# A change to a kernel

A Trainium2 kernel in Tile. Each change is traced through the code before it is run; then its result is given, and at the end why.

## The inputs

From the reference program:

~~~python
D_MODEL = 1024
BATCH = 1
SEQ = 256
DEPTH = 2
CTX_LEN = 256
GRID_W = 64
Q_BLOCK = 128
ROPE_THETA = 10000.0
NORM_EPS = 1e-6
HY_WIDTH = D_MODEL // 4
HY_SHORT = 3
HY_EMB = 33
HY_FILTER_HIDDEN = 64
HY_FAST_DECAY = 0.3
HY_SLOW_DECAY = 1.5
HY_DECAY_TARGET = 1e-2
DIFF_HEADS = 4
DIFF_WIDTH = D_MODEL // 4
DIFF_V_DIM = DIFF_WIDTH // DIFF_HEADS
DIFF_QK_DIM = DIFF_V_DIM // 2
GQA_HEAD_DIM = 64
GQA_WIDTH = D_MODEL // 2
GQA_HEADS = GQA_WIDTH // GQA_HEAD_DIM
GQA_KV_HEADS = GQA_HEADS // 4
GQA_REP = GQA_HEADS // GQA_KV_HEADS
MIX_WIDTH = HY_WIDTH + DIFF_WIDTH + GQA_WIDTH
OFF_DQ = 3 * HY_WIDTH
OFF_DK = OFF_DQ + 2 * DIFF_HEADS * DIFF_QK_DIM
OFF_DV = OFF_DK + 2 * DIFF_HEADS * DIFF_QK_DIM
OFF_GQ = OFF_DV + DIFF_WIDTH
OFF_GK = OFF_GQ + GQA_WIDTH
OFF_GV = OFF_GK + GQA_KV_HEADS * GQA_HEAD_DIM
IN_COLS = OFF_GV + GQA_KV_HEADS * GQA_HEAD_DIM
IN_SPLITS = [OFF_DQ, OFF_DK, OFF_DV, OFF_GQ, OFF_GK, OFF_GV]
D_FF = 256 * math.ceil(8 * D_MODEL / 3 / 256)
~~~

The reference program's inputs, by name, type and shape:

~~~text
x: float32 [1, 256, 1024]
c: float32 [1, 1024]
ctx: float32 [1, 256, 1024]
c_ctx: float32 [1024]
w_ada: float32 [2, 1024, 6144]
b_ada: float32 [2, 6144]
g_mix: float32 [2, 1024]
g_ffn: float32 [2, 1024]
w_in: float32 [2, 1024, 2304]
w_out: float32 [2, 1024, 1024]
hy_conv_w: float32 [2, 3, 768]
hy_conv_b: float32 [2, 768]
hy_w1: float32 [2, 33, 64]
hy_b1: float32 [2, 64]
hy_w2: float32 [2, 64, 64]
hy_b2: float32 [2, 64]
hy_w3: float32 [2, 64, 512]
hy_freq: float32 [2, 64]
hy_skip: float32 [2, 256]
diff_lq1: float32 [2, 32]
diff_lk1: float32 [2, 32]
diff_lq2: float32 [2, 32]
diff_lk2: float32 [2, 32]
diff_subln: float32 [2, 64]
gqa_qnorm: float32 [2, 64]
gqa_knorm: float32 [2, 64]
ffn_wg: float32 [1, 1024, 2816]
ffn_wu: float32 [1, 1024, 2816]
ffn_wd: float32 [1, 2816, 1024]
moe_router: float32 [1, 1024, 8]
moe_wg: float32 [1, 8, 1024, 3584]
moe_wu: float32 [1, 8, 1024, 3584]
moe_wd: float32 [1, 8, 3584, 1024]
g_final: float32 [1024]
~~~

## The kernel

This version passes the check below. Parts that the changes do not touch are left out, as marked.

~~~python
import math
from contextlib import ExitStack
import numpy as np
import concourse.bass as bass
import concourse.tile as tile
from concourse import mybir
from concourse._compat import with_exitstack
F32 = mybir.dt.float32
F32R = mybir.dt.float32r
I32 = mybir.dt.int32
AF = mybir.ActivationFunctionType
OP = mybir.AluOpType
AX = mybir.AxisListType
PSUM = bass.MemoryType.PSUM
D = 1024
KC = D // 128
SEQ = 256
DEPTH = 2
HY = 256
DFF = 2816
NE = 8
DFFE = 3584
EPS = 1e-6
DH, DQK, DV = 4, 32, 64
GH, GKV, GD = 8, 2, 64
OFF_DQ, OFF_DK, OFF_DV, OFF_GQ, OFF_GK = 768, 1024, 1280, 1536, 2048
R_CW, R_CB, R_SKIP, R_SUB, R_B1, R_B2, R_FREQ, R_GM, R_GF, R_BA = 0, 18, 24, 26, 27, 28, 29, 30, 38, 46
R_ALL = 94
MAGIC = 12582912.0
TWO_PI_HI = 6.28125
TWO_PI_MID = float(np.float32(2 * math.pi - 6.28125))
TWO_PI_LO = float(np.float32(2 * math.pi - 6.28125 - np.float64(np.float32(2 * math.pi - 6.28125))))
PI_SAFE = 3.1415925
CAPS = [192, 160, 96, 96, 64, 64, 64, 32]
COLS = [(0, 0, 0, "B"), (128, 1, 0, "B"), (256, 0, 128, "A"), (320, 4, 0, "A"), (384, 5, 0, "A"), (448, 6, 0, "A"),
# ... lines 36 to 41 stand in the diff
def trunk(ctx: ExitStack, tc: tile.TileContext, I, out, dbg=None):
    nc = tc.nc
    V, S, G, PE = nc.vector, nc.scalar, nc.gpsimd, nc.tensor
    def show(name, ap):
        if dbg is not None and name in dbg:
            nc.sync.dma_start(dbg[name], ap)
    def show4(name, aps):
        if dbg is not None and name in dbg:
            for t, ap in enumerate(aps):
                nc.sync.dma_start(dbg[name][:, t], ap)
    dr = ctx.enter_context(tc.tile_pool(name="spill", bufs=1, space=bass.MemoryType.DRAM))
    kq = ctx.enter_context(tc.tile_pool(name="keep", bufs=1))
    pa = ExitStack()
    kp = pa.enter_context(tc.tile_pool(name="consts", bufs=1))
    psum = pa.enter_context(tc.tile_pool(name="psum", bufs=2, space=PSUM))
    def bank(group, dt=F32):
        return psum.tile([128, 512], dt, name="ps" + group, tag=group, bufs=4 if group == "a" else 2)
    def run(g):
        for _ in g:
            pass
    def merge(*streams):
        done = [0] * len(streams)
        while True:
            left = [(done[j] / n, j) for j, (_, n) in enumerate(streams) if done[j] < n]
# ... lines 66 to 75 left out
    def fr(ap):
        return ap.bitcast(F32)
# ... lines 78 to 84 left out
    identr = kq.tile([128, 128], F32R, name="identr")
    V.tensor_copy(identr, kc1[:, 0:128])
# ... lines 87 to 91 left out
    for i in range(DEPTH):
        rT.append(kp.tile([128, 128], F32, name=f"rT{i}"))
# ... lines 94 to 100 left out
    def head_params():
        nc.sync.dma_start(vecs, I["p_vecs"].rearrange("(o l) c -> o l c", o=1).to_broadcast([128, 2, 256]))
        nc.sync.dma_start(rope, I["k_rope"].rearrange("(t p) c -> p t c", p=128))
        for i in range(DEPTH):
            V.tensor_scalar(vecs[:, i, 0:64], vecs[:, i, 0:64], -GD ** -0.5, None, op0=OP.mult)
            gn.append(vecs[:, i, 0:128].rearrange("p (a d) -> p a d", a=2))
            lam.append(kp.tile([128, 1], F32, name=f"lam{i}"))
            ls = kp.tile([128, 2], F32, name="ls", bufs=2)
            for j in range(2):
                a, b = [vecs[:, i, 128 + 64 * j + 32 * m:160 + 64 * j + 32 * m] for m in range(2)]
                V.scalar_tensor_tensor(a, a, 1.0, b, op0=OP.mult, op1=OP.mult, accum_out=ls[:, j:j + 1])
            S.activation(ls, ls, AF.Exp)
            V.tensor_sub(lam[i], ls[:, 0:1], ls[:, 1:2])
            V.tensor_scalar(lam[i], lam[i], 0.8 - 0.6 * math.exp(-0.3 * i), -1.0, op0=OP.add, op1=OP.mult)
    C4 = [kp.tile([128, 2, 2, 256], F32R, name=f"c4{j}") for j in range(2)]
    Hf = [None, None]
    def filters():
        with tc.tile_pool(name="flt", bufs=1) as fp:
# ... lines 119 to 125 left out
            for i in range(DEPTH):
                o = slice(64 * i, 64 * i + 64)
# ... lines 128 to 132 left out
            for j in range(4):
# ... lines 134 to 136 left out
                S.activation(t[:, 0], raw, AF.Copy)
                G.tensor_sub(t[:, 1], raw, fr(t[:, 0]))
                dft.append(t)
                yield
            a = feat
            for w, r in ((w1.rearrange("k l n -> k (l n)"), R_B1), (w2, R_B2)):
# ... lines 143 to 146 left out
                V.tensor_scalar(y, ps[:, 0:256], rT[0][:, r:r + 1], rT[0][:, R_FREQ:R_FREQ + 1], op0=OP.add,
                                op1=OP.mult)
                V.tensor_scalar(k, y, 1.0 / (2 * math.pi), MAGIC, op0=OP.mult, op1=OP.add)
                G.tensor_scalar(k, k, MAGIC, None, op0=OP.subtract)
                for cc in (TWO_PI_HI, TWO_PI_MID, TWO_PI_LO):
                    V.scalar_tensor_tensor(y, k, -cc, y, op0=OP.mult, op1=OP.add)
# ... lines 153 to 156 left out
            for i in range(DEPTH):
                o = slice(64 * i, 64 * i + 64)
                hd = []
                for t in range(2):
                    ps = bank("s")
                    PE.matmul(ps, a[o, 128 * t:128 * t + 128], w3[o], start=True, stop=True)
                    hd.append(fp.tile([128, 512], F32, name="hd", tag="hd", bufs=2))
# ... lines 164 to 166 left out
                for j in range(2):
                    hs = fp.tile([128, 2, 256], F32, name="hs", tag="hs", bufs=2)
                    for t in range(2):
                        if j == 0:
                            G.tensor_add(hs[:, t], hd[t][:, 0:256], hd[t][:, 256:512])
                        else:
                            G.tensor_sub(hs[:, t], hd[t][:, 256:512], hd[t][:, 0:256])
                    hh = fp.tile([128, 2, 256], F32R, name="hh", tag="hh")
                    hl = fp.tile([128, 2, 256], F32R, name="hl", tag="hl")
                    S.activation(hh, hs, AF.Copy)
                    V.tensor_sub(hl, hs, fr(hh))
# ... lines 178 to 181 left out
                    for kt in range(2):
                        sl = slice(128 * kt, 128 * kt + 128)
                        for th in range(2):
                            mm3(ps[:, 256 * kt:256 * kt + 256], (cm[:, 0, th, sl], cm[:, 1, th, sl]),
                                (hh[:, th], hl[:, th]), th == 0, th == 1)
                    S.activation(hf.rearrange("p a b -> p (a b)"), ps, AF.Copy, scale=1.0 / 256)
# ... lines 188 to 190 left out
    wk = pa.enter_context(tc.tile_pool(name="wk", bufs=2))
    up = pa.enter_context(tc.tile_pool(name="up", bufs=1))
    def wraw(src, a, b, pool=None, bufs=3):
        raw = (pool or wp).tile([128, a, b], F32, name="raw", tag="raw", bufs=bufs)
        nc.sync.dma_start(raw, src)
        return raw
    def wload(src, a, b, raw=None):
        raw = wraw(src, a, b) if raw is None else raw
        hi = wp.tile([128, a, b], F32R, name="whi", tag="whi")
        lo = wp.tile([128, a, b], F32R, name="wlo", tag="wlo")
        S.activation(hi, raw, AF.Copy)
        V.tensor_sub(lo, raw, fr(hi))
        return hi, lo
    def rows_k(w, c0, n, k0=0, k1=KC):
        return w[128 * k0:128 * k1, c0:c0 + n].rearrange("(k p) n -> p k n", p=128)
    def mm3(ps, l, r, first, last):
        PE.matmul(ps, l[0], r[0], start=first, stop=False)
        PE.matmul(ps, l[0], r[1], start=False, stop=False)
        PE.matmul(ps, l[1], r[0], start=False, stop=last)
    held, ada_tag = {}, ["t"]
    def ada_part(i, v, *pool, hbs=(0, 1)):
        if (i, v) not in held:
            held[i, v] = wk.tile([128, D], F32, name="adp", tag="adp", bufs=2)
        adp = held[i, v]
        for hb in hbs:
            ps = bank(ada_tag[0])
            for kh in range(4):
                raw = wraw(rows_k(I["w_ada"][i], D * v + 512 * hb, 512, 2 * kh, 2 * kh + 2), 2, 512, *pool)
# ... lines 219 to 222 left out
                if kh == 3:
                    S.activation(adp[:, 512 * hb:512 * hb + 512], ps, AF.Copy)
                yield
    def ada_cols(i, v, r=None, *pool, hbs=(0, 1)):
# ... lines 227 to 237 left out
        V.tensor_add(col, ps[:, 2 * k0:2 * k1].rearrange("p (k s) -> p k s", s=2), b[:, :, None].to_broadcast(sh))
        if r is not None:
            g = rT[i][:, r + k0:r + k1]
            V.scalar_tensor_tensor(col, col, 1.0, g[:, :, None].to_broadcast(sh), op0=OP.add, op1=OP.mult)
        yield
    cols = {}
    def ada_rows(i, v, dst):
        adp = held.pop((i, v))
        S.dma_start(adp[2:3], I["b_ada"][i:i + 1, D * v:D * v + D])
        for hb in range(2):
            sl = slice(512 * hb, 512 * hb + 512)
            for s, d in enumerate(dst):
                ps = bank("t")
                PE.matmul(ps, sel[:, 2 + 128 * s:130 + 128 * s], adp[:, sl], start=True, stop=True)
                S.activation(d[:, sl], ps, AF.Copy)
    def ada_sum(i, v, n, then, *args):
        acc = [wk.tile([128, D], F32, name="acc", tag="aTl" if s else "aTh") for s in range(n)]
        for k in range(KC):
            for hb in range(2):
                sl = slice(512 * hb, 512 * hb + 512)
                raw = wk.tile([128, 512], F32, name="raw", tag="t2k", bufs=4)
                c0 = D * v + 512 * hb
                nc.sync.dma_start(raw, I["w_ada"][i, 128 * k:128 * k + 128, c0:c0 + 512])
                for s, a in enumerate(acc):
                    c = cst[:, k, s:s + 1]
                    if k == 0:
                        S.activation(a[:, sl], raw, AF.Copy, scale=c)
                    else:
                        V.scalar_tensor_tensor(a[:, sl], raw, c, a[:, sl], op0=OP.mult, op1=OP.add)
                yield
        then(i, v, acc, *args)
        yield
    def sum_cols(i, v, acc, ones, r=None):
        n = len(acc)
        ps = bank("t")
        for k in range(KC):
            for s in range(n):
                PE.matmul(ps[:, n * k + s:n * k + s + 1], acc[s][:, 128 * k:128 * k + 128], ones[:, 0:1], start=True,
# ... lines 276 to 279 left out
        V.tensor_add(cols[i, v], ps[:, 0:n * KC].rearrange("p (k s) -> p k s", s=n), b[:, :, None].to_broadcast(sh))
        if r is not None:
            g = rT[i][:, r:r + KC]
            V.scalar_tensor_tensor(cols[i, v], cols[i, v], 1.0, g[:, :, None].to_broadcast(sh), op0=OP.add, op1=OP.mult)
    def sum_rows(i, v, acc, ones, dst):
        for hb in range(2):
            sl = slice(512 * hb, 512 * hb + 512)
            row = wk.tile([1, 512], F32, name="brow", tag="t2k", bufs=4)
            S.dma_start(row, I["b_ada"][i:i + 1, D * v + 512 * hb:D * v + 512 * hb + 512])
            for a, d in zip(acc, dst):
                V.tensor_add(a[0:1, sl], a[0:1, sl], row)
                ps = bank("t")
                PE.matmul(ps, ones, a[:, sl], start=True, stop=True)
                S.activation(d[:, sl], ps, AF.Copy)
    def load_x(s):
        xs = [wk.tile([128, D], F32, name="xn", tag="aTl" if s else "aTh") for _ in range(2)]
# ... lines 296 to 298 left out
    def normed(H, s, xs=None):
        ss = wk.tile([128, 2, 2], F32, name="ss", tag="ss", bufs=2)
        rs = wk.tile([128, 2], F32, name="rs", tag="rs", bufs=2)
        if xs is None:
            srcs = H[2 * s:2 * s + 2]
            xs = [wk.tile([128, D], F32, name="xn", tag="aTl" if s else "aTh") for _ in range(2)]
        else:
            srcs = xs
        for hb in range(2):
            for t in range(2):
                sq = wk.tile([128, 512], F32, name="sq", tag="e", bufs=5)
                S.activation(sq, srcs[t][:, 512 * hb:512 * hb + 512], AF.Square, accum_out=ss[:, t, hb:hb + 1])
        V.tensor_add(rs, ss[:, :, 0], ss[:, :, 1])
        V.tensor_scalar(rs, rs, 1.0 / D, EPS, op0=OP.mult, op1=OP.add)
        G.tensor_tensor(rs, rs, nhalf[:, 0:2], op=OP.pow)
        for t in range(2):
            V.tensor_scalar(xs[t], srcs[t], rs[:, t:t + 1], None, op0=OP.mult)
# ... lines 316 to 323 left out
    def modulate(s, ps, k2, col_a, col_b, uh, ul):
        tk = slice(256 * s, 256 * s + 256)
        u = wk.tile([128, 2, 256], F32, name="u", tag="t2k", bufs=4)
        for kk in range(2):
            k = 2 * k2 + kk
            S.activation(u[:, kk], ps[:, 256 * kk:256 * kk + 256], AF.Identity, bias=col_b[:, k, s:s + 1],
                         scale=col_a[:, k, s:s + 1])
        V.tensor_copy(uh[:, 2 * k2:2 * k2 + 2, tk], u)
        V.tensor_sub(ul[:, 2 * k2:2 * k2 + 2, tk], u, fr(uh[:, 2 * k2:2 * k2 + 2, tk]))
    def norm_T(col_a, col_b, uh, ul, xss):
        for s, xs in enumerate(xss):
            for k2 in range(KC // 2):
                modulate(s, turn_x(xs, k2), k2, col_a, col_b, uh, ul)
    def xblock(u, w, c0, n, tiles, take, pst=None, done=0):
# ... lines 338 to 340 left out
        for k0 in range(done, KC, kc):
            hi, lo = wload(rows_k(w, c0, n, k0, k0 + kc), kc, n)
            for t, a, b in tiles:
                if k0 == 0:
                    pst[t] = bank("a")
                tk = slice(128 * t, 128 * t + 128)
# ... lines 347 to 365 left out
    def evac(dst, src):
        evac_n[0] += 1
        if evac_n[0] % 2:
            S.activation(dst, src, AF.Copy)
        else:
            V.tensor_copy(dst, src)
# ... lines 372 to 386 left out
        at = half_of("aTh")
# ... lines 388 to 403 left out
    def mixer(i, u, streams, pools, begun, first, extra):
# ... lines 405 to 408 left out
        def take_dqk(t, ps):
            isq = t < nq
            n = 16 if isq else 8
            src = ps[:, 0:32 * n].rearrange("p (m d) -> p m d", d=32)
            if t < 2:
                src = rope_apply(src, n, 16, cosd[:, t], sind[:, t], "rp")
            st = wk.tile([128, 16, 3, 32], F32R, name="st", tag="st", bufs=1)
            if isq:
                S.activation(st[:, 0:8, 0::2], src[:, 0:8, None, :].to_broadcast([128, 8, 2, 32]), AF.Copy,
                             scale=-DQK ** -0.5)
# ... lines 419 to 497 left out
        def head_norm(src, nh, t, j):
            sq = wk.tile([128, nh, GD], F32, name="hsq", tag="t2k", bufs=4)
            ss = wk.tile([128, nh], F32, name="hss", tag=f"hss{j}", bufs=2)
# ... lines 501 to 540 left out
        def short_conv(ct, ps, dst):
            r = rT[i]
            S.activation(dst, ps, AF.Identity, bias=r[:, R_CB + ct:R_CB + ct + 1],
                         scale=r[:, R_CW + 6 + ct:R_CW + 7 + ct])
# ... lines 545 to 577 left out
        qg.append(ap_.tile([128, GH, ntok], F32R, name="qg", tag="X1"))
# ... lines 579 to 665 left out
                    t = [wk.tile([128, streams, 256], F32, name="pt", tag="t2k", bufs=4) for _ in range(2)]
# ... lines 667 to 690 left out
        def diff_norm():
            on = wk.tile([128, 4, 256], F32, name="on", tag="st", bufs=1)
            for t in range(nq):
                p3 = od[:, t].rearrange("p (h d) -> p h d", d=64)
                sq = wk.tile([128, DH, 64], F32, name="dsq", tag="t2k", bufs=4)
                ss = wk.tile([128, DH], F32, name="dss", tag="dss", bufs=2)
# ... lines 697 to 719 left out
        for hb in range(2):
# ... lines 721 to 733 left out
    def residual(ps, t, hb, gate, H):
        sl = slice(512 * hb, 512 * hb + 512)
# ... lines 736 to 738 left out
    def dense_ffn(u, gate, H, ap_):
        FT = DFF // 128
        half = FT // 2
        for fh in range(2):
            hh = ap_.tile([128, half, 512], F32R, name="hh", tag="hh")
            hl = ap_.tile([128, half, 512], F32R, name="hl", tag="hl")
            for f0 in range(0, half, 2):
                nf = min(2, half - f0)
                c0 = 128 * (fh * half + f0)
                kc = 1024 // (128 * nf)
                pst = [(bank("a"), bank("a")) for _ in range(nf)]
                for k0 in range(0, KC, kc):
                    ws = [wload(rows_k(I[n][0], c0, 128 * nf, k0, k0 + kc), kc, 128 * nf)
                          for n in ("ffn_wg", "ffn_wu")]
                    for j in range(nf):
                        cs = slice(128 * j, 128 * j + 128)
# ... lines 755 to 759 left out
                for j in range(nf):
# ... lines 761 to 764 left out
                    S.activation(hh[:, f0 + j], sg, AF.Copy)
                    V.tensor_sub(hl[:, f0 + j], sg, fr(hh[:, f0 + j]))
            for hb in range(2):
                pst = [bank(g) for g in "stst"]
                for f0 in range(0, half, 2):
                    nf = min(2, half - f0)
                    r0 = 128 * (fh * half + f0)
                    hi, lo = wload(I["ffn_wd"][0][r0:r0 + 128 * nf, 512 * hb:512 * hb + 512]
                                   .rearrange("(k p) n -> p k n", p=128), nf, 512)
                    for t in range(4):
                        tk = slice(128 * t, 128 * t + 128)
# ... lines 776 to 779 left out
                for t in range(4):
                    residual(pst[t], t, hb, gate[t // 2], H)
# ... lines 782 to 785 left out
    def gates(i, v, n, pool):
        gts = [pool.tile([128, D], F32, name="gt", tag=f"gt{s}") for s in range(n)]
# ... lines 788 to 790 left out
    def begin():
        pst = {t: bank("a") for t in range(4)}
        def products(ts, ws):
            for t in ts:
                tk = slice(128 * t, 128 * t + 128)
# ... lines 796 to 799 left out
        with tc.tile_pool(name="start", bufs=1) as stp, tc.manual_schedule(
                engines={ET.PE, ET.Activation, ET.DVE, ET.SP}):
            def ada(v, hb):
                run(ada_cols(0, v, R_GM if v else None, stp, 8, hbs=(hb,)))
# ... lines 804 to 829 left out
    for i in range(DEPTH):
# ... lines 831 to 833 left out
        if H is None:
# ... lines 835 to 837 left out
        show(f"u{i}", fr(u[0]))
        with ExitStack() as mx:
            def pools(name):
                return mx.enter_context(tc.tile_pool(name=f"{name}{i}", bufs=1))
# ... lines 842 to 844 left out
        if H is None:
            hp = ctx.enter_context(tc.tile_pool(name="res", bufs=1, side="right"))
            H = []
            for j, nm in enumerate(("x", "ctx")):
                h = hp.tile([128, 2, D], F32, name="H", tag=f"H{j}")
                S.dma_start(h, I[nm].rearrange("o (t p) d -> p (o t) d", p=128))
                H += [h[:, 0], h[:, 1]]
        with tc.tile_pool(name=f"prj{i}", bufs=1) as gp:
# ... lines 853 to 855 left out
        if not last:
            u = new_u()
            norm_T(cols[i, 4], cols[i, 3], *u, [normed(H, s) for s in range(2)])
            with tc.tile_pool(name="ffn", bufs=1) as fp:
                gt = [fp.tile([128, D], F32, name="gt", tag=f"gt{s}") for s in range(n)]
                for v in (2, 5):
                    held[i + 1, v] = wk.tile([128, D], F32, name="adp", tag="adp", bufs=2)
                ones = fp.tile([128, 128], F32, name="ones")
                G.memset(ones, 1.0)
# ... lines 865 to 875 left out
    hd = dr.tile([128, 2, D], F32, name="hd")
    for t in range(2):
        S.dma_start(hd[:, t], H[t])
    for a in range(2):
        S.dma_start(ud[a], fr(u[a][:, :, 0:256]))
    mr = ctx.enter_context(tc.tile_pool(name="moer", bufs=1, side="right"))
    gtf = mr.tile([128, D], F32, name="gtf")
    with tc.tile_pool(name="route", bufs=1) as rp:
        krow = rp.tile([128, 392], F32, name="krow")
        S.dma_start(krow, I["k_row"].to_broadcast([128, 392]))
# ... lines 886 to 889 left out
        slot = krow[:, 200:392]
# ... lines 891 to 898 left out
        V.tensor_sub(rws[:, :, 1], rw, fr(rws[:, :, 0]))
# ... lines 900 to 913 left out
        S.activation(gtf, held.pop((i, 5)), AF.Copy)
        utok = [mr.tile([128, 2, D], F32R, name="utok", tag="hA", bufs=2), hp.tile([128, 2, D], F32R, name="utok", tag="H1")]
        for a in range(2):
            for t in range(2):
                for kh in range(2):
                    ps = bank("s", F32R)
                    for k in range(4):
                        PE.transpose(ps[:, 128 * k:128 * k + 128], u[a][:, 4 * kh + k, 128 * t:128 * t + 128], identr)
                    S.activation(utok[a][:, t, 512 * kh:512 * kh + 512], fr(ps), AF.Copy)
        def place(val, n, name):
            sh = [128, n, NE, NE]
            a = val[:, :, None, :].to_broadcast(sh)
            b = val[:, :, :, None].to_broadcast(sh)
# ... lines 927 to 931 left out
            V.tensor_mul(eq1, eq1, jlt[:, None].to_broadcast(sh))
# ... lines 933 to 938 left out
        V.reduce_max(lm, lg, axis=AX.X)
        ge = rp.tile([128, 2, NE], F32, name="ge")
        V.tensor_sub(ge, lg, lm[:, :, None].to_broadcast([128, 2, NE]))
# ... lines 942 to 944 left out
        V.reduce_sum(gs, ge, axis=AX.X)
        V.reciprocal(gs, gs)
        gates_e = mr.tile([128, 2, NE], F32, name="gates_e")
        V.tensor_mul(gates_e, ge, gs[:, :, None].to_broadcast([128, 2, NE]))
# ... lines 949 to 957 left out
        V.scalar_tensor_tensor(pos, mask, -1000.0, pc[:, 8:24].rearrange("p (t e) -> p t e", e=8), op0=OP.mult,
                               op1=OP.add)
        perm = rp.tile([128, NE, NE], F32, name="perm")
        V.tensor_tensor(perm, place(cnt, 1, "c")[:, 0, None, :].to_broadcast([128, NE, NE]), rr, op=OP.is_equal)
        def permuted(val, n, dst):
            sh = [128, n, NE, NE]
            tmp = rp.tile(sh, F32, name="ptmp", bufs=2)
            V.tensor_mul(tmp, val[:, :, None, :].to_broadcast(sh), perm[:, None].to_broadcast(sh))
# ... lines 966 to 981 left out
        pick = mr.tile([128, 2, 768], F32R, name="pick")
        for c0, r, b, kind in COLS:
            w = WIDE[kind]
            for t in range(2):
                V.tensor_scalar(pick[:, t, c0:c0 + w], slot[:, b:b + w], posr[:, t, r:r + 1], None, op0=OP.is_equal)
    show("um", fr(utok[0]))
# ... lines 988 to 996 left out
    rawp = pm.enter_context(tc.tile_pool(name="raws", bufs=RAW))
    mp = pm.enter_context(tc.tile_pool(name="moe", bufs=1))
    mps = pm.enter_context(tc.tile_pool(name="mps", bufs=4, space=PSUM))
    def mbank(tag, dt=F32):
        return mps.tile([128, 512], dt, name="m" + tag, tag=tag, bufs={"b": 3, "a": 3, "q": 2}[tag])
    def load_raw(src, a, b):
        raw = rawp.tile([128, a, b], F32, name="raw", tag="raw")
        nc.sync.dma_start(raw, src)
        return raw
    newest = [None]
    def split_w(raw, a, b):
        hi = mp.tile([128, a, b], F32R, name="whi", tag="whi", bufs=2)
        lo = mp.tile([128, a, b], F32R, name="wlo", tag="wlo", bufs=2)
        S.activation(hi, raw, AF.Copy)
        newest[0] = V.tensor_sub(lo, raw, fr(hi))
        return hi, lo
    def mload(src, a, b):
        return split_w(load_raw(src, a, b), a, b)
    def wblock(w, e, r0, nr, c0, ncol):
        src = w[0][e, r0:r0 + nr, c0:c0 + ncol]
        return src.rearrange("o (k p) n -> p (o k) n", p=128)
    WG, WU, WD = I["moe_wg"], I["moe_wu"], I["moe_wd"]
    NF = DFFE // 128
    xs, acc = {}, []
    units = {r: [] for r in range(NE)}
    for c0, r, _, kind in COLS:
        u = units[r]
        if kind == "C" and u and u[-1][0] == "C" and len(u[-1]) == 2:
            u[-1] += (c0,)
        else:
            u.append((kind, c0))
    hB, hF, half = {}, {}, {}
    now, due = [0], {}
    def after(n, fn, *args):
        due.setdefault(now[0] + n, []).append((fn, args))
    def drive(rounds):
        flat = [(n, s) for n, rnd in enumerate(rounds) for s in rnd]
        raws, tiles, ahead = {}, {}, [0, 0]
# ... lines 1035 to 1038 left out
        def split(rnd):
            while ahead[1] < len(flat) and flat[ahead[1]][0] <= rnd:
                s = flat[ahead[1]][1]
                load(ahead[1] + 1)
                raw = raws.pop(ahead[1])
                tiles[ahead[1]] = (raw,) + (split_w(raw, *s[2]) if s[3] else ())
                ahead[1] += 1
        load(RAW)
        first_tokens()
        split(0)
        n = 0
        with tc.manual_schedule(engines={mybir.EngineType.PE}):
            old = []
            for r, rnd in enumerate(rounds):
                for s, t in old:
                    s[3](t)
                old = [(s, tiles[n + i]) for i, s in enumerate(rnd) if s[3]]
                for i, s in enumerate(rnd):
                    if s[4]:
                        s[4](tiles[n + i])
                    tiles.pop(n + i)
                n += len(rnd)
                split(r + 1)
                load(n + RAW)
                for fn, args in due.pop(now[0], []):
# ... lines 1064 to 1069 stand in the diff
                for fn, args in due.pop(now[0]):
                    fn(*args)
    def beside(main, others, tail):
        out, j, n = [], 0, len(main) // 2
        for i in range(n):
            upto = (i + 1) * (len(others) - tail) // n
            out.append(main[2 * i:2 * i + 2] + others[j:upto])
            j = upto
        while j < len(others):
            out.append(others[j:j + 4])
            j += 4
        return out
    def weave(*streams):
        out, done = [], [0] * len(streams)
        total = [sum(map(len, g)) * (1 if i else 0.8) for i, g in enumerate(streams)]
        while any(streams):
            j = min((done[j] / total[j], j) for j in range(len(streams)) if streams[j])[1]
            g = streams[j].pop(0)
            done[j] += len(g)
            out += g
        return out
    def gather(c0, n, dst):
        for k in range(KC):
            ps = mbank("b")
            for a in range(2):
                o = ps[:, n * a:n * a + n] if len(dst) > 1 else ps[:, 0:n]
                for t in range(2):
                    PE.matmul(o, utok[a][:, t, 128 * k:128 * k + 128], pick[:, t, c0:c0 + n],
                              start=(t == 0 and (len(dst) > 1 or a == 0)), stop=(t == 1 and (len(dst) > 1 or a == 1)))
            if len(dst) > 1:
                for j, x in enumerate(dst):
                    evac(x[:, k], ps.rearrange("p (a s) -> p a s", a=2)[:, :, 128 * j:128 * j + 128])
            else:
                evac(dst[0][:, k], ps[:, 0:n])
    def mm_few(o, n, xs_, w, first, last):
        for j, x in enumerate(xs_):
            s = x.shape[1]
            for h in range(128 // s):
                PE.matmul(o[s * h:s * h + s, n * j:n * j + n], x, w[:, n * h:n * h + n], start=first and j == 0, stop=last,
                          tile_position=(0, s * h), skip_group_check=True)
    def products(r, dense, few, load, shape):
        fns = [fn if any((u[0] == "B") == (fn is dense) for u in units[r]) else None for fn in (dense, few)]
        return r, load, shape, *fns
    def up(r, fb):
        bk = {}
        c0, width = UPS[fb]
        kn = 1024 // width
        ring = "b" if units[r][0][0] == "B" else "a"
        def step(j, k0):
            first, last = k0 == 0, k0 + kn == KC
            def dense(wt):
                u = units[r][0]
                if first:
                    bk[u] = [mbank(ring) for _ in range(width // 512)]
                x, o = xs[u], bk[u]
                for i in range(kn):
                    k = k0 + i
                    for h, oh in enumerate(o):
                        cs = slice(512 * h, 512 * h + 512)
                        mm3(oh, (x[:, k, 0], x[:, k, 1]), (wt[1][:, i, cs], wt[2][:, i, cs]), first and i == 0,
# ... lines 1130 to 1132 left out
            def few(wt):
                for u in units[r]:
                    if u[0] != "B":
                        if first:
                            bk[u] = [mbank(ring)]
                        for i in range(kn):
                            mm_few(bk[u][0], width * WIDE[u[0]] // 128, [x[:, k0 + i] for x in xs[u]], wt[0][:, i],
                                   first and i == 0, last and i == kn - 1)
                        if last:
                            activate(u, r, fb, j, bk[u])
            return products(r, dense, few, lambda: wblock((WG, WU)[j], ex(r), 128 * k0, 128 * kn, c0, width),
                            (kn, width))
        return [[step(j, k0) for j in range(2) for k0 in range(0, KC, kn)]]
    def activate(u, r, fb, j, o):
        w = UPS[fb][1] * WIDE[u[0]] // 128 * (len(u) - 1)
        if j == 0:
            n = 8 * WIDE[u[0]] * (len(u) - 1)
            half[u] = mp.tile([128, n], F32, name="sg", tag={1024: "big", 512: "sgA", 256: "sgC"}[n],
                              bufs=2 if n == 1024 else 3)
        sg = half[u]
        for h, oh in enumerate(o):
# ... lines 1154 to 1157 left out
            else:
                V.tensor_mul(s, s, oh[:, 0:n])
                after(1 + h, turn, u, r, fb, h, s)
    def turn(u, r, fb, h, s):
        q = mbank("q")
# ... lines 1163 to 1165 left out
        w, m = WIDE[u[0]], len(u) - 1
        f0, g, n = UPS[fb][0] // 128, 128 // w, n // m
        for j in range(m):
            q4 = q[:, 128 * n * j:128 * n * j + 128 * n].rearrange("p (c s) -> p c s", s=128)
            if u[0] == "B":
                if h == 0:
                    hB[r, fb] = mp.tile([128, UPS[fb][1] // 128, 128], F32, name="hB", tag="hB" if fb < 3 else "hB3",
                                        bufs=3 if fb < 3 else 1)
                evac(hB[r, fb][:, 4 * h:4 * h + n], q4)
            else:
# ... lines 1176 to 1178 left out
                evac(hF[u][:, f0:f0 + g * n, j].rearrange("p (a c) s -> p c a s", a=g),
                     q4.rearrange("p c (a s) -> p c a s", a=g))
    def down(r):
        o, cut = {}, {}
        ring = "b" if units[r][0][0] == "B" else "a"
        def step(f):
            first, last = f == 0, f == NF - 1
            def dense(wt):
                u = units[r][0]
                if first:
                    o[u] = [mbank(ring) for _ in range(2)]
                fb, c = divmod(f, 8)
                if f % 2 == 0:
                    s = mp.tile([128, 2, 2, 128], F32R, name="stB", tag="stB", bufs=2)
                    src = hB[r, fb][:, c:c + 2]
                    S.activation(s[:, 0], src, AF.Copy)
                    V.tensor_sub(s[:, 1], src, fr(s[:, 0]))
                    cut[0] = s
                s = cut[0]
                for h, oh in enumerate(o[u]):
                    cs = slice(512 * h, 512 * h + 512)
                    mm3(oh, (s[:, 0, f % 2], s[:, 1, f % 2]), (wt[1][:, 0, cs], wt[2][:, 0, cs]), first, last)
                if last:
                    take(u, o[u])
                    after(0, finish, r)
            def few(wt):
                for u in units[r]:
                    if u[0] != "B":
                        if first:
                            o[u] = [mbank(ring)]
                        mm_few(o[u][0], 8 * WIDE[u[0]], [hF[u][:, f, j] for j in range(len(u) - 1)], wt[0][:, 0],
                               first, last)
                        if last:
                            take(u, o[u])
                if last and units[r][0][0] != "B":
                    after(0, finish, r)
            return products(r, dense, few, lambda: wblock(WD, ex(r), 128 * f, 128, 0, D), (1, D))
        return [[step(f) for f in range(NF)]]
    ys = {}
    def take(u, o):
        ys[u] = []
        n = min(512, 8 * WIDE[u[0]] * (len(u) - 1))
# ... lines 1221 to 1264 stand in the diff
        g = gates_r[:, t, r:r + 1]
        if not fin:
# ... lines 1267 to 1274 stand in the diff
        return [s for g in groups for s in g]
    class Final:
        def __init__(self):
            self.gf = mp.tile([128, D], F32, name="gf", tag="xB")
            nc.sync.dma_start(self.gf, I["g_final"].rearrange("(o d) -> o d", o=1).to_broadcast([128, D]))
            fo = hp.tile([128, 2, D], F32, name="fo", tag="H0")
            nc.sync.dma_start(fo, hd)
# ... lines 1282 to 1294 stand in the diff
                o, ss = self.o[t], self.ss[:, t]
# ... lines 1296 to 1305 stand in the diff
              hp.tile([128, KC, 2, 128], F32R, name="xB", tag="H0")]
        gather(0, 256, xB)
        xF = mp.tile([128, KC, 512], F32, name="xF", tag="xF")
        gather(256, 512, [xF])
        for r in range(NE):
            for u in units[r]:
                w = WIDE[u[0]]
                xs[u] = xB[u[1] // 128] if u[0] == "B" else [xF[:, :, c0 - 256:c0 - 256 + w] for c0 in u[1:]]
# ... lines 1314 to 1320 stand in the diff
        uT = [mp.tile([128, KC, 256], F32R, name=f"uT{a}", tag=("xB", "xF")[a]) for a in range(2)]
        for a in range(2):
            for kh in range(2):
                raw = rawp.tile([128, 4, 256], F32, name="raw", tag="raw")
                nc.sync.dma_start(raw, ud[a][:, 4 * kh:4 * kh + 4])
                S.activation(uT[a][:, 4 * kh:4 * kh + 4], raw, AF.Copy)
        for e in range(NE):
            es = slice(e, e + 1)
            d = [[mbank("b"), mbank("ba"[t])] for t in range(2)]
            for fb in range(DFFE // 256):
                hh = mp.tile([128, 2, 256], F32R, name="hh", tag="big", bufs=2)
                hl = mp.tile([128, 2, 256], F32R, name="hl", tag="big", bufs=2)
                sg = mp.tile([128, 512], F32, name="sgf", tag="sgA", bufs=3)
                for a, w in enumerate((WG, WU)):
                    ps = [mbank("a")[:, 0:256] for _ in range(2)]
                    for kh in range(2):
                        wt = mload(wblock(w, es, 512 * kh, 512, 256 * fb, 256), 4, 256)
                        for j in range(2):
                            cs_ = slice(128 * j, 128 * j + 128)
                            for k in range(4):
                                kk = 4 * kh + k
                                mm3(ps[j], (wt[0][:, k, cs_], wt[1][:, k, cs_]), (uT[0][:, kk], uT[1][:, kk]),
                                    kk == 0, kk == KC - 1)
                    for j in range(2):
# ... lines 1345 to 1347 left out
                        else:
                            V.tensor_mul(sj, sj, ps[j])
                            S.activation(hh[:, j], sj, AF.Copy)
                            V.tensor_sub(hl[:, j], sj, fr(hh[:, j]))
                for j in range(2):
                    wd = mload(wblock(WD, es, 256 * fb + 128 * j, 128, 0, D), 1, D)
                    for t in range(2):
                        tk = slice(128 * t, 128 * t + 128)
                        for hb in range(2):
                            hs = slice(512 * hb, 512 * hb + 512)
                            mm3(d[t][hb], (hh[:, j, tk], hl[:, j, tk]), (wd[0][:, 0, hs], wd[1][:, 0, hs]),
                                fb == 0 and j == 0, fb == DFFE // 256 - 1 and j == 1)
            for t in range(2):
                for hb in range(2):
                    sl = acc[0][:, t, 512 * hb:512 * hb + 512]
                    V.scalar_tensor_tensor(sl, d[t][hb], gates_e[:, t, e:e + 1], sl, op0=OP.mult, op1=OP.add)
        again = Final()
        for t in range(2):
            for hb in range(2):
                again.add(t, hb)
# ... lines 1368 to 1420 left out
def kernel(**inputs):
# ... lines 1422 to 1424 left out
    arrays, I = {}, {}
# ... lines 1426 to 1430 left out
        I[n] = nc.dram_tensor(f"in_{n}_dram", a.shape, mybir.dt.from_np(a.dtype), kind="ExternalInput").ap()
    out = nc.dram_tensor("out_0_dram", (1, SEQ, D), F32, kind="ExternalOutput").ap()
# ... lines 1433 to 1436 left out
~~~

## The check

Each version is built for the chip and then run in the instruction-level simulator with its race detector on. The run must end, and the outputs must be finite and agree with the reference within bounds. A version can fail by a data race, a semaphore race, a deadlock, NaN or inf, wrong values, a read of memory that it has not written, or a refusal by the build. The simulator fills memory that was never written with NaN and refuses most reads of bytes that still belong to an earlier tile. Tile gives a tile its slot at its first write; tiles of one tag take their slots in the order in which the code first writes them, while other ready work may be reordered; a deadlock over slots is found when the kernel is built. The race detector takes semaphore waits and drains, with what follows from them, as order. Queue order serves between TensorE's matmuls and transposes, except in the row-tile case below; on another engine it does not order a compute instruction's write after an earlier compute instruction's read, whatever the distance. It also counts as data races, when nothing orders them, two engines on one PSUM bank and 32-partition quadrant, reads included; two matmuls from different row tiles of one tiling mode into one bank and quadrant; and two Pool instructions in which different Q7 cores both read or both write the same 16 partitions, the cores being counted from each operand's start partition. A wait on an engine's compute instruction covers its earlier compute instructions. Most reads of SBUF or PSUM bytes last written under another tensor's name are refused, padding included.

## Change 1, to the kernel above

~~~diff
--- before.py
+++ after.py
@@ -36,6 +36,7 @@
         (512, 1, 128, "C"), (544, 2, 0, "C"), (576, 2, 32, "C"), (608, 2, 64, "C"), (640, 3, 0, "C"), (672, 3, 32, "C"),
         (704, 3, 64, "C"), (736, 7, 0, "C")]
 WIDE = {"B": 128, "A": 64, "C": 32}
+LAST = 6
 RAW = 16
 UPS = [(0, 1024), (1024, 1024), (2048, 1024), (3072, 512)]
 @with_exitstack
@@ -1064,6 +1065,7 @@
                     fn(*args)
                 now[0] += 1
                 if r == len(rounds) - 3:
+                    places(rnd[-1][0])
                     fin.append(Final())
             while due:
                 now[0] = min(due)
@@ -1220,55 +1222,86 @@
         n = min(512, 8 * WIDE[u[0]] * (len(u) - 1))
         for ob in o:
             tag = "big" if u[0] == "B" else "yA" if n == 512 else "yC"
-            y = mp.tile([128, 2, n], F32R, name="y" + u[0], tag=tag, bufs=1 if tag == "yA" else 2)
-            S.activation(y[:, 0], ob[:, 0:n], AF.Copy)
-            V.tensor_sub(y[:, 1], ob[:, 0:n], fr(y[:, 0]))
+            y = mp.tile([128, 2, n], F32R, name="y" + u[0], tag=tag, bufs=2 if tag == "big" else 1)
+            src = ob[:, 0:n]
+            if fin:
+                src = mp.tile([128, n], F32, name="yg", tag="sgA", bufs=3)
+                V.tensor_mul(src, ob[:, 0:n], fin[0].gy)
+            S.activation(y[:, 0], src, AF.Copy)
+            V.tensor_sub(y[:, 1], src, fr(y[:, 0]))
             ys[u].append(y)
+    pts = {}
+    def turned(pds):
+        q = mbank("q", F32R)
+        for t in range(2):
+            PE.transpose(q[:, 128 * t:128 * t + 128], pds[t], identr)
+        p = mp.tile([128, 2, 128], F32R, name="ptF", tag="ptF", bufs=4)
+        evac(p, fr(q[:, 0:256]).rearrange("p (t s) -> p t s", s=128))
+        return p
+    def direct(r, u):
+        return u[0] == "B" or u[0] == "A" and r in (0, LAST)
+    def places(r):
+        for u in units[r]:
+            if u[0] == "B":
+                pts[u] = turned([pick[:, t, u[1]:u[1] + 128] for t in range(2)])
+            elif direct(r, u):
+                pd = mp.tile([128, 2, 2, 64], F32R, name="pd", tag="pt")
+                G.tensor_copy(pd, fr(pick[:, :, None, u[1]:u[1] + 64]).to_broadcast([128, 2, 2, 64]))
+                pts[u] = turned([pd[:, t].rearrange("p a s -> p (a s)") for t in range(2)])
     def finish(r):
-        pt = {}
-        for u in units[r]:
+        if not fin:
+            places(r)
+        near = [u for u in units[r] if direct(r, u)]
+        far = [(u, j, c0) for u in units[r] if not direct(r, u) for j, c0 in enumerate(u[1:])]
+        cells = [(hb, t) for hb in range(2) for t in range(2)]
+        if near:
+            for j, (hb, t) in enumerate(sorted(cells, key=lambda x: x[1]) if fin else cells):
+                after(1 + j // 2, scatter, r, t, hb, near)
+        if far:
+            c0 = min(far[0][2], 640)
+            pts["far", r] = turned([pick[:, t, c0:c0 + 128] for t in range(2)])
+            together(r, 0, far, c0)
+            for hb in range(2):
+                if hb:
+                    after(3, together, r, 1, far, c0)
+                for t in range(2):
+                    after(3 + 3 * hb, scatter, r, t, hb, ["far"])
+    zs = {}
+    def together(r, hb, far, c0):
+        z = mp.tile([128, 2, 512], F32R, name="z", tag="z", bufs=1)
+        G.memset(fr(z), 0.0)
+        for u, j, c in far:
             w = WIDE[u[0]]
-            for j, c0 in enumerate(u[1:]):
-                if u[0] == "B":
-                    pds = [pick[:, t, c0:c0 + 128] for t in range(2)]
+            n = 8 * w
+            for i in range(512 // n):
+                q = 512 // n * hb + i
+                G.dma_start(fr(z[c - c0:c - c0 + w, :, n * i:n * i + n]), fr(ys[u][0][w * q:w * q + w, :, n * j:n * j + n]))
+        zs[r] = z
+    fin = []
+    def scatter(r, t, hb, parts):
+        o = mbank("q")
+        c0 = 512 * hb
+        ops = []
+        for u in parts:
+            for a in range(2):
+                if u == "far":
+                    ops.append((pts[u, r][:, t], zs[r][:, a]))
+                elif u[0] == "B":
+                    ops.append((pts[u][:, t], ys[u][hb][:, a]))
                 else:
-                    g = 128 // w
-                    pd = mp.tile([128, 2, g, w], F32R, name="pd", tag="pt")
-                    G.tensor_copy(pd, fr(pick[:, :, None, c0:c0 + w]).to_broadcast([128, 2, g, w]))
-                    pds = [pd[:, t].rearrange("p a s -> p (a s)") for t in range(2)]
-                q = mbank("q", F32R)
-                for t in range(2):
-                    PE.transpose(q[:, 128 * t:128 * t + 128], pds[t], identr)
-                p = mp.tile([128, 2, 128], F32R, name="pt" + u[0], tag="ptF", bufs=6)
-                evac(p, fr(q[:, 0:256]).rearrange("p (t s) -> p t s", s=128))
-                pt[u, j] = p
-        n = 256 if any(u[0] == "C" for u in units[r]) else 512
-        for j, (c0, t) in enumerate((c0, t) for c0 in range(0, D, n) for t in range(2)):
-            after(1 + j // 2, scatter, r, t, c0, n, pt)
-    fin = []
-    def scatter(r, t, c0, n, pt):
-        o = mbank("q")[:, 0:n]
-        ops = []
-        for u in units[r]:
-            w = WIDE[u[0]]
-            for j in range(len(u) - 1):
-                for a in range(2):
-                    if u[0] == "B":
-                        ops.append((pt[u, j][:, t], ys[u][c0 // 512][:, a, c0 % 512:c0 % 512 + n]))
-                    else:
-                        q, i = divmod(c0, 8 * w)
-                        i += 8 * w * j
-                        ops.append((pt[u, j][w * q:w * q + w, t], ys[u][0][w * q:w * q + w, a, i:i + n]))
+                    s = slice(64 * hb, 64 * hb + 64)
+                    ops.append((pts[u][s, t], ys[u][0][s, a]))
         for j, (l, m) in enumerate(ops):
             PE.matmul(o, l, m, start=(j == 0), stop=(j == len(ops) - 1))
-        sl = acc[0][:, t, c0:c0 + n]
+        sl = acc[0][:, t, c0:c0 + 512]
         g = gates_r[:, t, r:r + 1]
         if not fin:
             V.scalar_tensor_tensor(sl, o, g, sl, op0=OP.mult, op1=OP.add)
         else:
             with tc.issue_after(newest[0].ins):
-                V.scalar_tensor_tensor(sl, o, g, gtf[:, c0:c0 + n], op0=OP.mult, op1=OP.mult)
-                fin[0].add(t, c0 // 512, sl)
+                sl = fin[0].o[t][:, c0:c0 + 512]
+                V.scalar_tensor_tensor(sl, o, g, sl, op0=OP.mult, op1=OP.add)
+                fin[0].add(t, hb)
     def whole(r):
         return [g for fb in range(len(UPS)) for g in up(r, fb)] + down(r)
     def flat(groups):
@@ -1282,13 +1315,14 @@
             self.o = [fo[:, t] for t in range(2)]
             self.sq = mp.tile([128, 512], F32, name="fsq", tag="sgA", bufs=3)
             self.ss = mp.tile([128, 2, 3], F32, name="fss", tag="fss")
+            self.gy = mp.tile([128, 512], F32, name="gy", tag="sgA", bufs=3)
+            for h in range(2):
+                G.tensor_copy(self.gy[64 * h:64 * h + 64], gtf[64 * h:64 * h + 64, 512 * h:512 * h + 512])
             for t in range(2):
                 G.tensor_mul(acc[0][:, t], acc[0][:, t], gtf)
                 G.tensor_add(self.o[t], self.o[t], acc[0][:, t])
-        def add(self, t, hb, part=None):
+        def add(self, t, hb):
             o = self.o[t][:, 512 * hb:512 * hb + 512]
-            if part is not None:
-                V.tensor_add(o, o, part)
             S.activation(self.sq, o, AF.Square, accum_out=self.ss[:, t, hb:hb + 1])
             (V if hb else G).tensor_mul(o, o, self.gf[:, 512 * hb:512 * hb + 512])
             if hb == 1:
@@ -1296,10 +1330,8 @@
                 V.tensor_add(ss[:, 2:3], ss[:, 0:1], ss[:, 1:2])
                 V.tensor_scalar(ss[:, 2:3], ss[:, 2:3], 1.0 / D, EPS, op0=OP.mult, op1=OP.add)
                 G.tensor_tensor(ss[:, 2:3], ss[:, 2:3], nhalf[:, 0:1], op=OP.pow)
-                if t == 0:
-                    V.tensor_scalar(o, o, ss[:, 2:3], None, op0=OP.mult)
-                else:
-                    S.activation(o, o, AF.Copy, scale=ss[:, 2:3])
+                V.tensor_scalar(o[:, 0:512], o[:, 0:512], ss[:, 2:3], None, op0=OP.mult)
+                S.activation(o[:, 512:1024], o[:, 512:1024], AF.Copy, scale=ss[:, 2:3])
                 nc.sync.dma_start(out[0, 128 * t:128 * t + 128], o)
     def first_tokens():
         xB = [mp.tile([128, KC, 2, 128], F32R, name="xB", tag="xB"),
@@ -1314,7 +1346,7 @@
         acc.append(hp.tile([128, 2, D], F32, name="acc", tag="H1"))
         G.memset(acc[0], 0.0)
     drive(beside(flat(whole(1) + whole(0)), weave(whole(7), whole(2) + whole(3)) + flat(whole(4) + whole(5) + whole(6)),
-                 20))
+                 32))
     flag = nc.values_load(ctli[0:1, 8:9], min_val=0, max_val=NE)
     with tc.If(flag > 0):
         G.memset(acc[0], 0.0)
~~~

### Trace

1. The diff in order.
 - `LAST = 6` is new.
 - `drive` calls `places(rnd[-1][0])` before `Final()`, three rounds from the end.
 - `take`: tag "yC" drops from 2 buffers to 1, "yA" stays at 1 and "big" at 2. When `fin` is set, `src` (tag "sgA") holds a product with `gy`.
 - `turned`, `direct` and `places` are new. "ptF" drops from 6 buffers to 4, and q banks are used.
 - `finish` splits the units into near and far. Far units go through `together`, which writes tile `z` (tag "z", bufs=1) by a Pool memset and Pool DMAs out of `ys`.
 - `scatter` uses full 512-column banks and updates `fin[0].o` directly.
 - `Final` gains `gy` (tag "sgA"), and `add` loses `part`.
 - The tail argument of `beside` goes from 20 to 32.

2. Units and routes. r0 has B at 0 and A at 256, both near. r1 has B at 128 (near) and C at 512 (far). r2 has ("C",544,576) and ("C",608); r3 has ("C",640,672) and ("C",704); r7 has ("C",736). All of these C units are far. r4 and r5 are far A units, and r6 is near. Is the base of `z` right? r7 gives min(736, 640) = 640, so its rows are 96:128. r3 gives rows 0, 32 and 64. r4 gives rows 0:64 of columns 320:448. The memset zeroes every other row, so foreign columns of `pick` meet zero.

3. Are the halves of `z` indexed right? For C, n = 256 and q = 2*hb+i. `mm_few` puts output columns 256q onward at partitions 32q. For A, n = 512 and q = hb, at partitions 64q. These agree. Both sides of the DMA are F32 views, so there is no cast, and it is issued from Pool, which may touch SBUF.

4. Is `gy` right for r6? Partitions 0:64 hold columns 0:512 of `gtf`, and 64:128 hold 512:1024. That matches the A layout in `ys`. `fin` is set in round len-3 and r6's take follows it, while r0's finish comes before it (step 5 gives the rounds).

5. The schedule, by hand. `up` gives 16+16+16+8 = 56 steps and `down` gives 28, so one expert is 84. `main` has 168 steps, so n = 84 rounds. `others` has 504, of which 472 are spread with `upto = (i+1)*472//84`. The last 32 make 8 rounds, 92 in all. `Final` is built in round 89. r0's last dense step runs in round 84, and r6's last step is in round 91.

6. The end of `weave`. Stream 0 (r7) weighs 67.2 and stream 1 (r2, r3) weighs 168. After its first 56 steps r7 stands at 0.833. Stream 1 reaches 140/168 = 0.833 before r3's `down`. The last two groups are therefore the `down` groups of r7 and r3, in either order, ending at indices 223 and 251. Call the earlier X and the later Y. For i=39, upto = 18880//84 = 224, so X ends in round 39. For i=43, upto = 247 and for i=44 it is 252, so Y ends in round 44. Both are few-only, so `after(0, finish, r)` runs in that same round.

7. r1 ends at main step 83, in round 41. Its few part runs there, so `take` creates its "yC" tile in round 41. Its dense part runs as `old` in round 42, so `finish(1)` runs in round 42. `together(1, 0)` follows at once, and `after(3, together, r, 1, far, c0)` puts the second half in round 45.

8. Which tiles share "yC"? X and Y are r7 and r3. Unit 736 and unit 704 each have n = 256, and so does r1's 512. The order of first writes is yX (39), y1 (41), yY (44), on one slot.

9. Which order does "z" take? zX0 in round 39. In round 42 come zX1 (queued earlier) and then z1_0. In round 44 comes zY0, and in round 45 z1_1. Y's second half is in round 47. This is one slot too, with zY0 before z1_1.

10. Does the first overlap close? y1 wants the slot in round 41, while yX is last read by `together(X,1)` in round 42. That DMA needs zX1, hence the release of zX0 by the X scatters of round 42. TensorE reaches them first: r0's few part needs one "b" bank, and r1's dense `take` frees two without touching "yC". r0's dense part needs more only in round 43. A late release alone is therefore harmless.

11. Does the second overlap close the same way? z1_0 is released by the r1 scatters of round 45. The next tile in line is zY0, whose first write `G.memset(fr(z), 0.0)` needs nothing but the slot. zY0 is freed only after `scatter(Y, t, 0, ["far"])` has read it, and that needs its DMAs from `ys`, yY among them. yY cannot be written until y1 leaves the single "yC" slot. y1's last reader is the DMA of `together(1, 1)`, which fills z1_1. z1_1 cannot have the "z" slot until zY0 leaves it.

12. That is a ring: zY0 → yY → release of y1 → DMA into z1_1 → release of zY0. Can reordering break it? Letting z1_1 go first would contradict the code order of first writes within tag "z". Letting yY go first would need a second "yC" buffer, and there is `1`. Swapping r7 with r3 leaves both on "yC", so the tie in step 6 does not matter.

13. Could the round counts be off by one in a way that matters? z1_1 would have to precede zY0, so Y's finish would have to be in round 45 or later. Index 251 lies below upto = 252 for i=44, and few parts run in their own round. `now[0]` rises once per round, so due[44] is emptied before due[45].

14. Remaining places, briefly. "ptF" around round 44 holds X, r1's B, r1's far tile and Y: four tiles in four buffers. `scatter` writes one whole q bank per group, with start on the first matmul only. In `add`, `o` is rebound before the last scale in a left-out line, and the old full-width store to `out` used the same name.

15. Weighing: layouts, indices and engines hold up. The slot ring among "z" and "yC" arises on every schedule that keeps the tag order, and it is met while the kernel is built, ahead of any numeric result. The forecast is a deadlock.

Verdict before the run: it deadlocks (chance of passing: 8 in 100).

### Result

The version deadlocked.

~~~text
DeadlockException: Deadlock detected!
Tile pd_16086 (needed by I-16087, InstTensorCopy from kernel.py::1249) is waiting for a slot of tag 'pt' of pool 'moe' (bufs=1); all of that tag's slots are held by pd_15986.
Tile yC_13448 (needed by I-13449, InstActivation from kernel.py::1230) is waiting for a slot of tag 'yC' (without tag= or offset=, a tile's tag is its name) of pool 'moe' (bufs=1); all of that tag's slots are held by yC_13004.
Tile z_13565 (needed by I-13566, InstMemset from kernel.py::1272) is waiting for a slot of tag 'z' (without tag= or offset=, a tile's tag is its name) of pool 'moe' (bufs=1); all of that tag's slots are held by z_13486.
Tile whi_13658 (needed by I-13660, InstActivation from kernel.py::1011) is waiting for a slot of tag 'whi' (without tag= or offset=, a tile's tag is its name) of pool 'moe' (bufs=2); all of that tag's slots are held by whi_13604, whi_13608.
Tile raw_13732 (needed by I-13733, InstDMACopy from kernel.py::1005) is waiting for a slot of tag 'raw' (without tag= or offset=, a tile's tag is its name) of pool 'raws' (bufs=16); all of that tag's slots are held by raw_13547, raw_13612, raw_13614, raw_13616, raw_13618, raw_13620, raw_13622, raw_13624, raw_13626, raw_13666, raw_13668, raw_13670, raw_13672, raw_13674, raw_13676, raw_13678.
Tile gf_16093 (needed by I-16094, InstDMACopy from kernel.py::1312) is waiting for a slot of tag 'xB' of pool 'moe' (bufs=1); all of that tag's slots are held by xB_8313.
If the tiles on a line above must be live at the same time, raise bufs= for their tag or give some of them another tag.
  line 1465, in kernel: with tile.TileContext(nc) as tc:
~~~

## Trying a fix

Step 12 found this ring. `yC_13448` is Y's tile and `yC_13004` r1's; `z_13486` is zY0 and `z_13565` is z1_1. A repair must start z1_1 before zY0, and scatter z1_1 before zY0 is scattered. Shorter delays give both without another buffer.

~~~diff
--- before.py
+++ after.py
@@ -1264,7 +1264,7 @@
             for hb in range(2):
                 if hb:
-                    after(3, together, r, 1, far, c0)
+                    after(2, together, r, 1, far, c0)
                 for t in range(2):
-                    after(3 + 3 * hb, scatter, r, t, hb, ["far"])
+                    after(2 + 2 * hb, scatter, r, t, hb, ["far"])
     zs = {}
     def together(r, hb, far, c0):
~~~

z1_1 now falls in round 44, queued before `finish(Y)`; in round 46 its scatters precede Y's first ones. Thus y1 is released before yY needs it, with no added space. The margin is a queue position, not a round. A hidden risk remains: the upper Pool copy into `gy` reads partitions 64:128 with cores 0 to 3, while `tensor_mul` reads them with cores 4 to 7. That may show as a race. Chance of passing: 50 in 100.

The patched version passed the check.

The run confirms that the shorter delays break the ring; it does not test either edit alone, and the patched version was not run on a chip. The patch cures the fault and takes no space. It gives up one round of delay before a far expert's first scatters and second `z` half, and two before its last scatters. The race feared above at `gy` was not reported. One sentence of the try is inexact: `take` asks for yY in the few part of round 44, ahead of `together(1, 1)` in the same round, so yY still waits for y1. What the patch removes is the wait of z1_1 for zY0, so the DMA that releases y1 no longer depends on yY. The "must" of the try is also too strong: `bufs=2 if tag == "big" else 1` is another place to mend, if space is freed elsewhere (the pools leave too little for one more "yC" slot), since a second "yC" slot would let yY be written without y1's release. That was not run.

## Why change 1 failed

The deciding rule comes from the stated check: tiles of one tag take their slots in the code order of their first writes, so a free tile cannot overtake a queued one. Before the change there was no `z` tile: `scatter` read `ys` directly, so the release of a "yC" tile never waited for a "z" slot, and "yC" had two slots.

On a chip. The build stops while the instructions are being ordered, so no program exists and nothing reaches a chip.

On a chip. The build stops while the instructions are being ordered, so no program exists and nothing reaches a chip.

The trace in hindsight. The forecast was right; steps 11 and 12 decide it. The rounds and indices of steps 5 to 7 hold when recounted, and the printed waits on 'yC' and 'z' settle the doubt whether reordering could break the ring. The patched version, which changes only the delays, passed, and that bears the ring out. One side remark is false: step 14 says that `o` is rebound in a left-out line, but `o, ss = self.o[t], self.ss[:, t]` is printed in the kernel, between two parts that stand in the diff. Step 8 leaves out expert 2's unit 608, also a "yC" tile, but it is written earlier and does not alter the ring. The verdict needs neither point.

To carry over. When a change adds a staging tile that shares few slots, or reduces the slots of its source, list the first writes of both tags by round across overlapping producers, and check whether a source's last reader needs a staging slot queued behind a tile that needs the next source.
